# A change to a kernel

A Trainium2 kernel in raw Bass. Each change is traced through the code before it is run; then its result is given, and at the end why.

## The inputs

From the reference program:

~~~python
D_MODEL = 1024
BATCH = 1
SEQ = 256
DEPTH = 2
N_GROUPS = 4
GROUP_WIDTH = D_MODEL // N_GROUPS
D_MIX = N_GROUPS * GROUP_WIDTH
HEAD_DIM = 64
CHUNK = 64
EPS = 1e-6
MASK_VALUE = -1e30
MIN_POS = 1e-30
HA = GROUP_WIDTH // HEAD_DIM
DK_A = HEAD_DIM
DV_A = HEAD_DIM
HB = GROUP_WIDTH // HEAD_DIM
DK_B = HEAD_DIM // 2
DV_B = HEAD_DIM
GLA_GATE_RANK = 16
GLA_GATE_NORMALIZER = 16.0
HC = GROUP_WIDTH // HEAD_DIM
MLA_Q_RANK = 256
MLA_KV_RANK = 128
MLA_NOPE = 64
MLA_ROPE = 32
MLA_V = HEAD_DIM
ROPE_THETA = 10000.0
Q_BLOCK = 128
HD = GROUP_WIDTH // HEAD_DIM
DK_D = HEAD_DIM
DV_D = HEAD_DIM
GDN_CONV = 4
D_FF = 2816
FFN_CONV = 3
IN_SPLITS = (
    HA * DK_A, HA * DK_A, HA * DV_A, HA * DV_A,
    HB * DK_B, HB * DK_B, HB * DV_B, GLA_GATE_RANK, HB * DV_B,
    MLA_Q_RANK, MLA_KV_RANK, MLA_ROPE,
    HD * DK_D, HD * DK_D, HD * DV_D, HD, HD, HD * DV_D,
)
D_IN = sum(IN_SPLITS)
N_HEADS_A = 4
N_HEADS_B = 4
N_HEADS_C = 4
N_HEADS_D = 4
N_KV_D = 2
IDX_HEADS = 8
def setup_inputs(seed=0):
    out = dict(first_inputs(seed))
    for name, value in second_inputs(seed + 1).items():
        if name != "x":
            out[name + "_2"] = value
    return out
def setup_inputs(seed=0):
    import zlib
    import numpy as np
    out = dict(_drawn_inputs(seed))
    spreads = {}
    factors = {'lambda_k1_2': 4.733,
     'lambda_q2_2': 3.273,
     'lambda_k2_2': 3.541,
     'diff_subln_2': 46.564,
     'sinks_2': 32.013,
     'norm_post_mix_2': 4.28,
     'norm_pre_mlp_2': 4.3,
     'norm_post_mlp_2': 14.652,
     'b_forget_2': 26.36}
    for name, (base, spread) in spreads.items():
        noise = np.random.default_rng([zlib.crc32(name.encode()), seed]).standard_normal(out[name].shape)
        drawn = base * np.exp(spread * noise) if base else spread * noise
        out[name] = jnp.asarray(drawn.astype(out[name].dtype))
    for name, factor in factors.items():
        out[name] = (out[name] * factor).astype(out[name].dtype)
    return out
~~~

## The kernel

This version passes the check below. Parts that the changes do not touch are left out, as marked.

~~~python
from contextlib import ExitStack
import numpy as np
import concourse.bass as bass
from concourse import mybir
F32 = mybir.dt.float32
ALU = mybir.AluOpType
ACT = mybir.ActivationFunctionType
AX = mybir.AxisListType
P = 128
T = 256
NT = T // P
DM = 1024
# ... lines 13 to 15 left out
HD = 64
EPS = 1e-6
NEG = -1e30
LEVELS = (1, 2, 4, 8, 16, 32, 64, 128)
CHUNK = 64
# ... lines 21 to 24 left out
class Psum:
    def __init__(self, nc, ctx, banks):
        self.t = banks
        self.full = [ctx.enter_context(nc.semaphore(f"bank{b}_filled")) for b in range(8)]
        self.free = [ctx.enter_context(nc.semaphore(f"bank{b}_freed")) for b in range(8)]
# ... lines 30 to 40 left out
class LayerBanks:
    def __init__(self, psum, layer):
        self.psum, self.layer = psum, layer
    def place(self, name):
        return self.psum.at[self.layer, name]
    def claim(self, pe, name, bank=None):
        psum = self.psum
        assert (self.layer, name) not in psum.at, name
        b = psum.following() if bank is None else bank
        psum.uses[b] += 1
        psum.at[self.layer, name] = (b, psum.uses[b])
        if psum.uses[b] > 1:
            pe.wait_ge(psum.free[b], psum.uses[b] - 1)
        return psum.t[:, b, :]
# ... lines 55 to 60 left out
    def bank(self, name):
        return self.psum.t[:, self.place(name)[0], :]
    def pair(self, name, other):
        a, b = self.place(name)[0], self.place(other)[0]
        return self.psum.t[:, a:b + 1:b - a, 0:2 * P].rearrange("p g (a c) -> p g a c", c=P)
    def full_of(self, name):
        return self.psum.full[self.place(name)[0]]
    def filled(self, name):
        b, n = self.place(name)
        return self.psum.full[b], n
    def freed(self, name):
        assert (self.layer, name) not in self.psum.given_back, name
        self.psum.given_back.add((self.layer, name))
        return self.psum.free[self.place(name)[0]], 1
# ... lines 75 to 81 left out
class Signals:
    def __init__(self, nc, ctx, per_layer, earlier=None):
        shared = [n for n in per_layer if earlier and n in earlier.sem]
        self.sem = {n: earlier.sem[n] if n in shared else ctx.enter_context(nc.semaphore(n)) for n in per_layer}
# ... lines 86 to 89 left out
    def due(self, layer, name, n):
        return self.sem[name], self.base[name] + layer * self.per_layer[name] + n
# ... lines 92 to 94 left out
class Ring:
    def __init__(self, nc, ctx, entries, slots):
        self.t = slots
        self.full = [ctx.enter_context(nc.semaphore(f"slot{s}_filled")) for s in range(SLOTS)]
        self.free = [ctx.enter_context(nc.semaphore(f"slot{s}_freed")) for s in range(SLOTS)]
        self.taken = ctx.enter_context(nc.semaphore("slots_taken"))
        self.rounded = ctx.enter_context(nc.semaphore("panels_rounded"))
        self.subtracted = ctx.enter_context(nc.semaphore("panels_subtracted"))
# ... lines 103 to 109 left out
    def load(self, sp, n):
        name, source, k, c0, c1 = self.entries[n]
        if source is not None:
# ... lines 113 to 116 left out
            for rows, columns, part in parts_of(source):
                sp.dma_start(view[:, rows, columns], part).then_inc(self.full[n % SLOTS], 16)
# ... lines 119 to 135 left out
    def freed(self, name):
        return self.ring.free[self.number(name) % SLOTS], 1
# ... lines 138 to 143 left out
class Memory:
    def __init__(self, nc, ctx, tag, parts):
        with ExitStack() as plain:
            self.plain = {n: plain.enter_context(nc.sbuf_tensor(f"{tag}_{n}", [P, w], F32)) for n, w in parts.items()}
        self.other = {f"{tag}_{n}": ctx.enter_context(nc.sbuf_tensor(f"{tag}_{n}_rounded", [P, w], mybir.dt.float32r))
# ... lines 149 to 152 left out
    def rounded(self, ap):
        return bass.AP(tensor=self.other[ap.tensor.name], offset=ap.offset, ap=ap.ap)
def as_float32(ap):
    return ap.bitcast(F32)
# ... lines 157 to 162 left out
def firsts(a, c):
    return a.rearrange("p r (s c) -> p r s c", c=2 * c)[:, :, :, 0:c]
def seconds(a, c):
    return a.rearrange("p r (s c) -> p r s c", c=2 * c)[:, :, :, c:2 * c]
def packed(a, c):
    return a.rearrange("p r (s c) -> p r s c", c=c)
def shaped(ap, *shape):
    if len(shape) == 1:
        return ap
    names = "abcd"[:len(shape)]
    sizes = {n: s for n, s in zip(names[1:], shape[1:])}
    return ap.rearrange(f"p ({' '.join(names)}) -> p {' '.join(names)}", **sizes)
# ... lines 175 to 192 left out
    for name, part in parts.items():
        assert next(part, "over") == "over", name
TAIL_PANELS = 3
class Kit:
    def __init__(self, nc, ctx, x, columns, rounded, hT, mixT, ident, eps, stat, junk):
        self.nc = nc
        self.hi_and_lo = shaped(rounded(columns(0, 2 * KT * T)), 2, KT, T)
        self.x, self.columns, self.rounded, self.hT, self.mixT = x, columns, rounded, hT, mixT
        self.ident, self.eps, self.stat, self.junk = ident, eps, stat, junk
        self.used = []
        self.sems = {n: ctx.enter_context(nc.semaphore(n)) for n in (
# ... lines 204 to 206 left out
    def statistics_of_y(self, act, psum, event, t, names):
        A_, s, junk = self.nc.scalar.activation, self.stat, self.junk
        act.wait_ge(*psum.filled(names[0]))
        A_(junk, psum.bank(names[0]), ACT.Square, accum_out=s[:, t:t + 1]).then_inc(self.sems["y_squared"], 1)
# ... lines 211 to 214 left out
        A_(junk, psum.bank(names[1]), ACT.Square, accum_out=s[:, 4 + t:5 + t]).then_inc(self.sems["y_squared"], 1)
# ... lines 216 to 218 left out
        A_(s[:, 8 + t:9 + t], s[:, 6 + t:7 + t], ACT.Exp, scale=-0.5).then_inc(self.sems["y_rstd"], 1)
    def statistics_of_x(self, act, event, t, x_halves, spare):
        A_, s = self.nc.scalar.activation, self.stat
# ... lines 222 to 228 left out
        A_(s[:, 18 + t:19 + t], s[:, 16 + t:17 + t], ACT.Exp, scale=-0.5).then_inc(self.sems["rstd"], 1)
        act.drain()
        A_(spare[:, 2 * t + 1, :], self.x[:, t, 512:DM], ACT.Copy, scale=s[:, 18 + t:19 + t]).then_inc(self.sems["upper_scaled"], 1)
# ... lines 232 to 240 left out
    def round_upper_half(self, act, t):
        self.nc.scalar.activation(self.rounded(self.mixT[:, 4:8, t * P:(t + 1) * P]), self.hT[:, 4:8, t * P:(t + 1) * P],
                                  ACT.Copy).then_inc(self.sems["upper_rounded"], 1)
# ... lines 244 to 262 left out
        out, bank = self.hT[:, 0:4, t * P:(t + 1) * P], shaped(psum.bank(f"{name}_{t}0"), 4, P)
# ... lines 264 to 273 left out
        V, rounded, tokens = self.nc.vector, self.rounded, slice(t * P, (t + 1) * P)
# ... lines 275 to 282 left out
        V, rounded, tokens = self.nc.vector, self.rounded, slice(t * P, (t + 1) * P)
# ... lines 284 to 290 left out
    def mm(self, out, lhsT, rhs, start=True, stop=True):
        ins = self.nc.tensor.matmul(out, lhsT, rhs, start=start, stop=stop)
        if self.used:
            ins.then_inc(*self.used.pop(0))
        return ins
# ... lines 296 to 303 left out
        last = self.mm(out[:, 0:T], w[1], h[:, 0, :], False, False)
# ... lines 305 to 308 left out
        for freed in self.used:
# ... lines 310 to 326 left out
    def rows_by(self, pe, psum, ring, what, lhs, panel, t, after=None):
# ... lines 328 to 340 left out
    def down(self, pe, psum, ring, lhs, n_panels, wait_product, after):
        banks = [psum.claim(pe, f"y{i}") for i in range(4)]
        end = n_panels - 1
        def part(n, tiles):
# ... lines 345 to 376 left out
def shape_constants1():
# ... lines 378 to 387 left out
    pair = np.zeros((P, 2, P), np.float32)
# ... lines 389 to 405 left out
    row, col = i[:, None] % CHUNK, i[None, :CHUNK]
# ... lines 407 to 409 left out
    level = np.zeros((P, 7, CHUNK), np.float32)
# ... lines 411 to 417 left out
    spans, pairs, chosen = np.zeros((P, 9, P), np.float32), np.zeros((P, 5, P), np.float32), np.zeros((P, 5, CHUNK), np.float32)
    for n, half in enumerate(LEVELS[:-1]):
# ... lines 420 to 422 left out
        spans[:, n] = block & np.where(t_at >= half, (s_at >= half) & (s_at <= t_at), (s_at < half) & (s_at > t_at))
        if 1 < half < CHUNK:
            pairs[:, n - 1] = (s_ // half) == (t_ // half)
            chosen[:, n - 1] = np.eye(P, dtype=np.float32)[:, np.arange(P) % (2 * half) < half]
    spans[:, 7], spans[:, 8] = i[:, None] > i[None, :], i[:, None] <= i[None, :]
    put("spans", spans)
    put("pairs", pairs)
    put("chosen", chosen)
# ... lines 431 to 433 left out
def params1(a):
# ... lines 435 to 440 left out
    def rows(v):
        v = np.asarray(v)
        return np.broadcast_to(v, (P,) + v.shape)
# ... lines 444 to 463 left out
    return out
SIGNALS1 = {
    "o_sq": 3, "code": 1, "v_T": 2, "mla_sq": 1, "mla_c": 2, "mla_cn": 1, "rot_in": 2, "qT": 1, "kT": 2, "probs": 2, "PT": 3, "mla_v": 1, "l2_sq": 1,
    "g_ready": 1, "qk_norm": 1, "level_X": 5, "lmat": 1, "level_T": 5, "tok_D": 1, "uw": 3, "qe": 1, "state_D": 4, "v_new": 4, "mix_split": 5, "gT":
# ... lines 468 to 474 stand in the diff
UT = D_FF2 // P
IDX_HEADS = 8
TOPK = 64
# ... lines 478 to 516 left out
def params2(a):
# ... lines 518 to 523 left out
    def rows(v):
        v = np.asarray(v)
        return np.broadcast_to(v, (P,) + v.shape)
# ... lines 527 to 553 left out
def panels1(A, layer):
# ... lines 555 to 559 left out
    def rows_of(half, n):
        w = wout(512 * half, 512 * half + 512)
        return w[:, 2:6, :] if n else [(slice(0, 2), ALL, w[:, 0:2, :]), (slice(2, 4), ALL, w[:, 6:8, :])]
# ... lines 563 to 570 left out
    return f"{('gate', 'up')[j % 2]}{q}" if q < FT // 2 else f"down{j - FT + 2}"
def block1(nc, ctx, kit, banks, ring_all, A):
    rounded, hT, mixT = kit.rounded, kit.hT, kit.mixT
    buf = Area(kit.columns(FIELD1, FIELD1 + N_SMALL1), N_SMALL1)
# ... lines 575 to 580 stand in the diff
        return ring_all.of(f"1{layer}")
    def due_in(layer):
        return lambda name, n: S.due(layer, name, n)
    const = buf(N_CONST1 - N_CONST0)
    gain_rows = buf(DM)
    par = buf(DEPTH, N_COLS1)
    def C(name, rows=P):
        lo, hi = CONST1[name]
        return const[0:rows, lo - N_CONST0:hi - N_CONST0]
# ... lines 590 to 598 left out
    work = Area(kit.columns(2 * KT * T, FIELD1), FIELD1 - 2 * KT * T)
# ... lines 600 to 607 left out
    Tm, Um, NTm = (work(8, CHUNK) for _ in range(3))
    cth = shaped(work.tensor[:, at:work.at], 6, T)
    Xm = work(8, CHUNK)
    at = work.at
    lstr, lincT = (work(8, CHUNK) for _ in range(2))
# ... lines 613 to 628 left out
    for m, n_rows in (("B", 1), ("A", 2)):
        if m == "A":
            for_C = work.at
        g = G[m] = Group()
        g.name, g.R = m, n_rows
        g.q, g.k, g.lf = (work(n_rows, T) for _ in range(3))
        g.vT, g.gate = work(2, T), work(2, T)
# ... lines 636 to 654 stand in the diff
    vtokC = area(NT, GW)
    assert area.at <= 10 * T
    cn = cT
    area = Area(work.tensor[:, for_levels:], 8 * T)
# ... lines 659 to 661 left out
    PT = {(0, 0): area(4, P), (1, 0): turn(4, P), (1, 1): turn(4, P)}
    front, back = Area(kit.columns(2 * KT * T, BACK1), FT * T), Area(kit.columns(BACK1, FIELD1), FIELD1 - BACK1)
# ... lines 664 to 682 left out
    CHUNKS = [slice(0, CHUNK), slice(CHUNK, P)]
    def by_rows(g, l):
        return g.P[:, l % 2, :, :].rearrange("p (a g) c -> p g a c" if g.R == 2 else "p (g a) c -> p g a c", a=2)
    def by_chunk(a, n):
        return a.rearrange("p h (t c j) -> p h t c j", t=NT, j=CHUNK)[:, :, :, n, :]
    LEVEL_STEPS = len(LEVELS) + 3
# ... lines 689 to 710 left out
    def tensor(pe, layer, following):
        psum, ring, due = psum_of(layer), ring_of(layer), due_in(layer)
        mm, mm3, used = kit.mm, kit.mm3, kit.used
# ... lines 714 to 730 left out
        def project_first(n, beside=iter(())):
            psum.claim(pe, IN_USES[n][0])
            project_rows(n, slice(0, P), beside)
# ... lines 734 to 741 left out
        def project():
            read = []
            for n in range(FIRST):
                used.extend(read)
                last = project_rows(n, slice(P, T), project_ba(1) if n == FIRST - 1 else iter(()))
# ... lines 747 to 771 left out
        def head_norm(g, name, bank=None):
# ... lines 773 to 775 left out
        def gla(g, m):
# ... lines 777 to 782 left out
            pe.wait_ge(*due("log_f", m + 1))
            b = psum.claim(pe, g.name + "_lf")
            for t in range(NT):
                for r in range(g.R):
                    at = (t * g.R + r) * P
                    last = transpose(b[:, at:at + P], g.lf[:, r, t * P:(t + 1) * P])
            last.then_inc(psum.full_of(g.name + "_lf"), 1)
            pe.wait_ge(*due("v_T", m + 1))
            b = psum.claim(pe, g.name + "_vt")
            for t in range(NT):
                for p in range(2):
                    last = transpose(b[:, t * T + p * P:t * T + (p + 1) * P], g.vT[:, p, t * P:(t + 1) * P])
            last.then_inc(psum.full_of(g.name + "_vt"), 1)
# ... lines 796 to 815 stand in the diff
                    b = [psum.claim(pe, name, bank) for name, bank in zip(names, for_scores)]
                    if not l:
                        pe.wait_ge(*due("vtok", m + 1))
                    if l < n - 1:
                        c = LEVELS[l]
                        choice = kit.ident[:, 0:P:2] if c == 1 else kit.ident[:, 0:CHUNK] if c == CHUNK else chosen[:, l - 1, :]
                        for t in range(NT):
                            mm(b[0][CHUNK * t:CHUNK * (t + 1), 2 * P:4 * P], choice, g.vtok[:, t, :])
                    pe.wait_ge(*due("kq", n * m + l + 1))
                    for r in range(g.R):
                        for half in range(2):
                            rows, columns = slice(HD * half, HD * half + HD), slice(r, r + 1) if g.R == 2 else slice(0, 2)
                            last = mm(b[half][:, columns.start * P:columns.stop * P], g.K[rows, l % 2, r, :], g.Q[rows, l % 2, columns, :])
                            if r == g.R - 1:
                                last.then_inc(psum.full_of(names[half]), 1)
                if s >= 3:
                    l = s - 3
                    if l < n - 1:
                        pe.wait_ge(*due("masked", (n - 1) * m + l + 1))
                        vf = g.VF[:, l % 2, :]
                    else:
                        pe.wait_ge(*due("last_scores", m + 1))
                        vf = g.vtok[:, 0, :]
                    for h in range(4):
                        rows, p = slice(HD * (h % 2), HD * (h % 2) + HD), h // 2
                        out = seconds(o[:, p * T:(p + 1) * T].unsqueeze(1), LEVELS[l])[rows, 0]
                        last = mm(out, vf[:, HD * h:HD * h + HD], packed(g.P[:, l % 2, h:h + 1, :], LEVELS[l])[:, 0], False, False)
                    last.then_inc(S["weighed"], 1)
                    if l == n - 1:
                        nothing = mm(o[:, :], shaped(C("spans"), 9, P)[0:1, 0, :], shaped(C("spans"), 9, P)[0:1, 0:4, :], False, True)
                        nothing.then_inc(psum.full_of(g.name + "_o"), 1)
                        name = g.name + "_diagonal"
                        b = psum.claim(pe, name, for_span)
                        if g.R == 2:
                            last = mm(b[:, :], C("heads64"), g.qk[:, :, :])
                        else:
# ... lines 852 to 857 stand in the diff
            psum.let_go(held)
            yield
            yield
        def mla():
# ... lines 862 to 928 left out
        def gdn():
# ... lines 930 to 951 left out
            last.then_inc(psum.full_of("spans"), 1)
# ... lines 953 to 981 left out
            for n in range(1, 6):
# ... lines 983 to 985 left out
                pe.wait_ge(*due("level_U", n))
# ... lines 987 to 991 left out
            pe.wait_ge(*due("level_U", 6))
# ... lines 993 to 1112 left out
    def scalar(act, layer, prepare=None):
        psum, ring, due = psum_of(layer), ring_of(layer), due_in(layer)
        PAR = par_of(layer)
        A_ = nc.scalar.activation
        step = Chain(act, S["act"], layer * SIGNALS1["act"])
        def round_weights(*names):
            for name in names:
                raw = ring.wait(act, name)
                ring.wait_free(act, name + "_hi")
                A_(rounded(ring.view(name + "_hi")), raw, ACT.Copy).then_inc(ring_all.rounded, 1)
        def drain_bank(name, out, signal, rows=slice(0, P), part=slice(0, 512), func=ACT.Copy, scale=1.0):
            act.wait_ge(*psum.filled(name))
            A_(out, psum.bank(name)[rows, part], func, scale=scale).then_inc(*psum.freed(name))
            if signal:
                act.drain().then_inc(S[signal], 1)
        def post_norm(g, name):
# ... lines 1129 to 1134 left out
            A_(g.rs[:, :, :], g.rs[:, :, :], ACT.Exp, scale=-0.5).then_inc(S["o_rstd"], 1)
        def gla(g, m, step):
            if m == 0:
                act.wait_ge(*due("af_f", 1))
                A_(g.lf[:, :, :], g.lf[:, :, :], ACT.Ln)
                A_(g.spare, g.spare, ACT.Ln, scale=2.0 ** 40).then_inc(S["af_ln"], 1)
            else:
                act.wait_ge(*due("gk_abs", 1))
                step(A_(g.spare, g.spare, ACT.Exp, scale=-1.0))
# ... lines 1144 to 1161 stand in the diff
                    for half in range(2):
                        act.wait_ge(*psum.filled(f"{g.name}_scores{l}{half}"))
                    A_(by_rows(g, l), psum.pair(f"{g.name}_scores{l}0", f"{g.name}_scores{l}1"),
                       ACT.Copy).then_inc(*psum.freed(f"{g.name}_scores{l}0"))
                    act.drain().then_inc(*psum.freed(f"{g.name}_scores{l}1"))
                    act.drain().then_inc(S["last_scores"], 1)
# ... lines 1168 to 1172 left out
        def project():
# ... lines 1174 to 1189 left out
            drain_bank("a_g", a.gate[:, :, :], "gate_th", func=ACT.Tanh, scale=0.5)
# ... lines 1191 to 1197 left out
            A_(a.lf[:, :, :], shaped(psum.bank("a_f"), 2, T), ACT.Sigmoid)
# ... lines 1199 to 1202 left out
            drain_bank("a_i", a.vT[:, :, :], "v_T")
# ... lines 1204 to 1206 left out
            drain_bank("b_v", bb.vT[:, :, :], "v_T")
            yield
            drain_bank("code", code[0:16, :], "code", slice(0, 16), slice(0, T))
            yield
            yield
            drain_bank("c_q", cT[:, 0:2, :], "mla_c")
# ... lines 1213 to 1215 left out
            A_(cT[:, 2, :], psum.bank("c_kvr")[:, 0:T], ACT.Copy)
            A_(kr[64:96, :], psum.bank("c_kvr")[64:96, T:2 * T], ACT.Copy).then_inc(*psum.freed("c_kvr"))
# ... lines 1218 to 1220 left out
        def mla():
# ... lines 1222 to 1229 left out
            A_(crs[:, :, :], crs[:, :, :], ACT.Exp, scale=-0.5).then_inc(S["mla_rstd"], 1)
            yield
            yield
            for j in range(2):
                act.wait_ge(*psum.filled(f"qT{j}"))
                A_(qT[0:96, 2 * j:2 * j + 2, :], shaped(psum.bank(f"qT{j}"), 2, T)[0:96], ACT.Copy).then_inc(*psum.freed(f"qT{j}"))
                act.drain().then_inc(S["rot_in"], 1)
            drain_bank("c_v", vtokC[:, :, :], "mla_v")
# ... lines 1238 to 1247 left out
            for t in range(NT):
                for kt in range(t + 1):
                    drain_bank(f"c_pt{t}{kt}", PT[t, kt][:, :, :], "PT")
                yield
                yield
        def gdn(step):
# ... lines 1254 to 1266 left out
            A_(lrs[:, :, :], lrs[:, :, :], ACT.Exp, scale=-0.5).then_inc(S["l2_rstd"], 1)
            yield
            drain_bank("brow", erow[:, :, :], "erow", func=ACT.Exp)
            act.wait_ge(*due("b_small", 1))
            A_(sm["eb"][:, :, :], sm["b"][:, :, :], ACT.Exp)
            A_(sm["fd"][:, :, :], sm["bl"][:, :, :], ACT.Exp).then_inc(S["b_exp"], 1)
# ... lines 1273 to 1275 left out
            A_(lincT[:, :, :], lincT[:, :, :], ACT.Exp).then_inc(S["decays"], 1)
            yield
            yield
            drain_bank("nt", NTm[:, :, :], "nt")
            yield
            yield
            for n in range(1, 6):
                drain_bank(f"X{n}", Xm[:, :, :], "level_X")
                yield
                yield
            drain_bank("u", uD[:, :, :], "uw")
            for n in range(2):
                act.wait_ge(*psum.filled(f"w{n}"))
                A_(by_chunk(wT, n), shaped(psum.bank(f"w{n}")[:, 0:T], 2, NT, CHUNK), ACT.Copy).then_inc(*psum.freed(f"w{n}"))
# ... lines 1290 to 1305 left out
        A_(lb[:, 0:2 * DEPTH], lb[:, 0:2 * DEPTH], ACT.Exp).then_inc(S["lb_exp"], 1)
# ... lines 1307 to 1320 left out
        for j in range(FT + 1):
            if j < FT:
# ... lines 1323 to 1325 left out
                A_(gpad[:, j % 2, 2:2 + T], psum.bank(f"gate_{j}")[:, T:2 * T], ACT.Copy).then_inc(S["ff_gate"], 1)
                act.wait_ge(*psum.filled(f"up_{j}"))
                A_(gl[:, j, :], psum.bank(f"up_{j}")[:, T:2 * T], ACT.Copy).then_inc(S["ff_up"], 1)
                act.wait_ge(*due("ff_added", j + 1))
                A_(gcv[:, j % 2, 0, :], gpad[:, j % 2, 2:2 + T], ACT.Copy, scale=fw[:, j, 2:3]).then_inc(S["ff_scaled"], 1)
                if j < FT - 1:
                    round_weights(panel_at(j + 1))
            if j:
                act.wait_ge(*due("ff_prod", j))
                A_(rounded(gh[:, j - 1, :]), gcv[:, (j - 1) % 2, 2, :], ACT.Copy).then_inc(S["g_hi"], 1)
# ... lines 1336 to 1349 left out
    def vector(dve, layer, prepare=None):
        psum, ring, due = psum_of(layer), ring_of(layer), due_in(layer)
        PAR = par_of(layer)
        V = nc.vector
        step = Chain(dve, S["dve"], layer * SIGNALS1["dve"])
        def subtract_rounded(*names):
            for name in names:
                dve.wait_ge(*ring.rounded_by_act(name))
                V.tensor_tensor(rounded(ring.view(name)), ring.view(name), as_float32(rounded(ring.view(name + "_hi"))),
                                ALU.subtract).then_inc(ring_all.subtracted, 1)
        def split(hi, lo, a):
# ... lines 1361 to 1363 left out
            V.tensor_tensor(rounded(lo), a, as_float32(rounded(hi)), ALU.subtract)
# ... lines 1365 to 1376 left out
        def gla(g, m, step):
            if m:
                dve.wait_ge(*psum.filled("gk"))
                V.tensor_scalar(g.lf[:, 0, :], psum.bank("gk")[:, 0:T], PAR("b_gk"), None, ALU.add).then_inc(*psum.freed("gk"))
                dve.drain()
                dve.wait_ge(*psum.filled("c_kvr"))
                V.scalar_tensor_tensor(g.spare, g.lf, -1.0, g.lf, ALU.mult, ALU.max).then_inc(S["gk_abs"], 1)
                step(V.tensor_scalar(g.lf, g.lf, 0.0, None, ALU.min))
                yield
                dve.wait_ge(*due("gk_ln", 1))
                step(V.tensor_tensor(g.lf, g.lf, g.spare, ALU.subtract))
                V.tensor_scalar(g.lf, g.lf, 1.0 / 16.0, None, ALU.mult).then_inc(S["log_f"], 1)
            else:
                yield
                dve.wait_ge(*due("af_ln", 1))
                V.tensor_tensor(g.lf, g.spare, g.lf, ALU.add).then_inc(S["log_f"], 1)
            yield
            R = g.R
# ... lines 1395 to 1400 stand in the diff
            for s in range(LEVEL_STEPS):
                if 2 <= s < n + 1:
                    l = s - 2
                    if l >= 2:
                        dve.wait_ge(*due("weighed", n * m + l - 1))
                    mask = kit.ident if LEVELS[l] == 1 else C("heads64") if LEVELS[l] == CHUNK else pairs[:, l - 1, :]
                    names = [f"{g.name}_scores{l}{half}" for half in range(2)]
                    for name in names:
                        dve.wait_ge(*psum.filled(name))
                    V.tensor_tensor(by_rows(g, l), psum.pair(*names), mask.unsqueeze(1).unsqueeze(1).broadcast_to([P, 2, 2, P]),
                                    ALU.mult).then_inc(*psum.freed(names[1]))
                    V.tensor_copy(g.VF[:, l % 2, :], psum.bank(names[0])[:, 2 * P:4 * P]).then_inc(*psum.freed(names[0]))
# ... lines 1413 to 1421 stand in the diff
            dve.wait_ge(*psum.filled(name))
            V.tensor_tensor(g.oT, shaped(psum.bank(name), 2, T), g.vT, ALU.mult).then_inc(*psum.freed(name))
            dve.wait_ge(*psum.filled(g.name + "_o"))
            dve.drain()
# ... lines 1426 to 1431 left out
        def project(a, bb, lower, rest, step):
# ... lines 1433 to 1453 left out
            V.tensor_tensor(sm["x"], zb[:, :, 4:8], PAR("dt_bias").unsqueeze(1).broadcast_to([P, NT, 4]), ALU.add)
# ... lines 1455 to 1476 left out
            for r in range(2):
                V.tensor_scalar(a.k[:, r, :], a.k[:, r, :], rest[:, r:r + 1], None, ALU.mult)
                last = V.tensor_scalar(a.lf[:, r, :], a.lf[:, r, :], rest[:, r:r + 1], lower[:, r:r + 1], ALU.mult, ALU.add)
            step(last)
            step(V.tensor_scalar(a.spare, a.lf, 1e-30, 2.0 ** -40, ALU.max, ALU.min))
            V.tensor_scalar(a.lf, a.lf, 2.0 ** -40, None, ALU.max).then_inc(S["af_f"], 1)
# ... lines 1483 to 1489 left out
        def mla(step):
# ... lines 1491 to 1501 left out
            V.tensor_tensor(kT[64:96, :, :], rtmp[64:96, 1:2, :].broadcast_to([32, 4, T]),
                            rtmp[64:96, 2:3, :].broadcast_to([32, 4, T]), ALU.add).then_inc(S["kr_done"], 1)
# ... lines 1504 to 1510 left out
            for j in range(2):
                name = f"rot{j}"
                dve.wait_ge(*psum.filled(name))
                V.tensor_tensor(rtmp[0:96, 2 * j:2 * j + 2, :], shaped(psum.bank(name), 2, T)[0:96],
                                sin[0:96, :].unsqueeze(1).broadcast_to([96, 2, T]), ALU.mult).then_inc(*psum.freed(name))
# ... lines 1516 to 1518 left out
            for t in range(NT):
                n = P * (t + 1)
                of = Pr[t]
                for j, name in enumerate(("c_sc0",) if not t else ("c_sc10", "c_sc11")):
                    dve.wait_ge(*psum.filled(name))
                    heads = 512 // n
                    V.scalar_tensor_tensor(of[:, heads * j:heads * j + heads, :], shaped(psum.bank(name), heads, n), 96 ** -0.5,
                                           C("causal")[:, P - P * t:T].unsqueeze(1).broadcast_to([P, heads, n]), ALU.mult, ALU.add).then_inc(*psum.freed(name))
# ... lines 1527 to 1536 left out
            for t in range(NT):
# ... lines 1538 to 1542 left out
                V.tensor_tensor(rounded(mixT[:, 4:6, tokens]), o, as_float32(rounded(hT[:, 4:6, tokens])), ALU.subtract).then_inc(*psum.freed(f"c_o{t}"))
                dve.drain().then_inc(S["mix_split"], 1)
                yield
        def gdn(step):
# ... lines 1547 to 1576 left out
            dve.wait_ge(*psum.filled("spans"))
            spans = shaped(psum.bank("spans"), 8, CHUNK)
            V.tensor_tensor(lstr, spans, of_all(C("hide_strict")), ALU.add)
            V.tensor_tensor(lincT, spans, of_all(C("hide_incl")), ALU.add).then_inc(*psum.freed("spans"))
# ... lines 1581 to 1613 left out
            dve.drain().then_inc(S["level_U"], 1)
# ... lines 1615 to 1623 left out
            for n in range(1, 6):
# ... lines 1625 to 1628 left out
                if n < 5:
                    dve.wait_ge(*psum.filled(f"TX{n}"))
                    V.tensor_tensor(Tm, Tm, shaped(psum.bank(f"TX{n}"), 8, CHUNK), ALU.subtract).then_inc(*psum.freed(f"TX{n}"))
                    dve.drain().then_inc(S["level_T"], 1)
                dve.wait_ge(*psum.filled(f"UX{n}"))
                V.tensor_tensor(Um, Um, shaped(psum.bank(f"UX{n}"), 8, CHUNK), ALU.subtract).then_inc(*psum.freed(f"UX{n}"))
                dve.drain().then_inc(S["level_U"], 1)
# ... lines 1636 to 1638 left out
            for c in range(4):
                t, tok0 = c // 2, CHUNK * (c % 2)
                toks = slice(tok0, tok0 + CHUNK)
                for q in range(2):
# ... lines 1643 to 1646 left out
                    V.tensor_tensor(vn, un, shaped(psum.bank(name)[:, 0:P], 2, HD)[toks], ALU.subtract).then_inc(*psum.freed(name))
                dve.drain().then_inc(S["v_new"], 1)
                yield
                if c < 3:
                    name = f"su{c}"
                    dve.wait_ge(*psum.filled(name))
                    for q in range(2):
                        rows = slice(HD * q, HD * q + HD)
                        for hp in range(2):
                            last = V.scalar_tensor_tensor(SD[rows, c + 1, hp, :], SD[rows, c, hp, :], erow[rows, 2 * t + hp, tok0 + CHUNK - 1:tok0 + CHUNK],
# ... lines 1657 to 1662 left out
            for n in range(2):
# ... lines 1664 to 1666 left out
                V.tensor_tensor(by_chunk(oD.oT, n), by_chunk(oD.oT, n), shaped(psum.bank(name)[:, 0:T], 2, NT, CHUNK), ALU.add).then_inc(*psum.freed(name))
# ... lines 1668 to 1685 left out
                yield
        def split_h_in():
            for t in range(NT):
                kit.split_h_in(dve, 2 * layer, t, psum.filled(f"d_ba{t}"))
# ... lines 1690 to 1695 stand in the diff
        V.tensor_tensor(shaped(lb[:, 0:4], 2, DEPTH), lg, lb[:, 8:10].unsqueeze(2).broadcast_to([P, 2, DEPTH]),
                        ALU.subtract).then_inc(S["lb_max"], 1)
        dve.wait_ge(*due("lb_exp", 1))
        step(V.tensor_reduce(lb[:, 8:10], shaped(lb[:, 0:4], 2, DEPTH), AX.X, ALU.add))
# ... lines 1700 to 1725 left out
        def low_part(j):
            dve.wait_ge(*due("g_hi", j + 1))
            V.tensor_tensor(rounded(gl[:, j, :]), gcv[:, j % 2, 2, :], as_float32(rounded(gh[:, j, :])), ALU.subtract)
# ... lines 1729 to 1790 left out
def panels2(A, layer):
# ... lines 1792 to 1795 left out
    def columns(lo, hi):
# ... lines 1797 to 1821 left out
def block2(nc, ctx, kit, banks, ring_all, A, earlier, earlier_spare):
    rounded, hT, mixT, x = kit.rounded, kit.hT, kit.mixT, kit.x
    S = Signals(nc, ctx, SIGNALS2, earlier)
    const_in, small_in, positions_in, p_in, rows_in, tables_made, angles = (
        ctx.enter_context(nc.semaphore(f"b2_{n}")) for n in (
# ... lines 1827 to 1837 left out
    def C(name, rows=P):
        lo, hi = CONST2[name]
        return const[0:rows, lo:hi]
# ... lines 1841 to 1916 left out
    def tensor(pe, layer, following):
        psum, ring, due = psum_of(layer), ring_of(layer), due_in(layer)
        mm, mm3, used = kit.mm, kit.mm3, kit.used
# ... lines 1920 to 1928 left out
        def turn(i):
            name, _, width, tiles = ROPED[i]
            pe.wait_ge(*due("raw", i + 1))
            b = psum.claim(pe, name + "_rot")
            mm(b[:, 0:tiles * T], C(("rot64", "rot32")[width]), raw[:, i % 2, 0:tiles, :]).then_inc(psum.full_of(name + "_rot"), 1)
# ... lines 1934 to 1960 left out
        def project():
            waiting, read = [], []
            h = (rounded(mixT), rounded(hT))
            for n, (name, panel, kind, parts) in enumerate(IN_USES):
                if n == 0:
                    small = project_small(1)
                    for i in range(FIRST):
                        project_rows(i, slice(P, T), small if i else iter(())).then_inc(psum.full_of(IN_USES[i][0]), 1)
# ... lines 1969 to 2200 left out
    def scalar(act, layer):
        psum, ring, due = psum_of(layer), ring_of(layer), due_in(layer)
        A_ = nc.scalar.activation
        def round_weights(*names):
            for name in names:
                raw = ring.wait(act, name)
                ring.wait_free(act, name + "_hi")
                A_(rounded(ring.view(name + "_hi")), raw, ACT.Copy).then_inc(ring_all.rounded, 1)
        def drain_bank(name, out, signal, rows=slice(0, P), part=slice(0, 512)):
            act.wait_ge(*psum.filled(name))
            A_(out, psum.bank(name)[rows, part], ACT.Copy).then_inc(*psum.freed(name))
            act.drain().then_inc(S[signal], 1)
# ... lines 2213 to 2222 left out
        def project():
            yield
            for name, panel, kind, parts in IN_USES:
                if name in ROPED_AT:
# ... lines 2227 to 2230 left out
                    drain_bank(name, raw[:, i % 2, 0:tiles, :], "raw", part=slice(0, tiles * T))
                elif name in ("b_q", "b_k"):
                    drain_bank(name, qk[name], "copied")
                elif name in vtok:
                    drain_bank(name, vtok[name], "copied", part=slice(0, NT * parts[1]))
# ... lines 2236 to 2258 left out
        def turned_rows_of(i, t):
# ... lines 2260 to 2262 left out
            for kt in range(t + 1):
                drain_bank(f"{name}_pt{t}{kt}", PTs[i % 2][:, kt, :, t * P:(t + 1) * P], "PT")
        def attend(i):
# ... lines 2266 to 2274 left out
            if name == "c":
                drain_bank("c_o", oT, "c_oT")
# ... lines 2277 to 2282 left out
                A_(ors, ors, ACT.Exp, scale=-0.5).then_inc(S["o_rstd"], 1)
                yield
                yield
            else:
                drain_bank(name + "_o", qk[name + "_q"], "o_copied")
# ... lines 2288 to 2305 left out
        def turn_p():
            drain_bank("pT", pT_lo, "pT_in")
            yield
        act.wait_ge(*due("lam_sum", 1))
        A_(lam[:, 66:68], lam[:, 64:66], ACT.Exp).then_inc(S["lam_exp"], 1)
# ... lines 2311 to 2321 left out
        drain_bank("proj0", proj[:, 0, :], "proj_out")
# ... lines 2323 to 2326 left out
        drain_bank("proj1", proj[:, 1, :], "proj_out")
        round_weights("up1")
        for i in range(2, 4):
            drain_bank(f"proj{i}", proj[:, i, :], "proj_out")
        for c in range(UT // 2 + 1):
            if c < UT // 2:
                round_weights(f"up{c + 2}" if c + 2 < UT // 2 else f"down{c + 2 - UT // 2}")
                for half in range(2):
                    act.wait_ge(*psum.filled(f"ff{c}{half}"))
                    A_(gh[:, 2 * c + half, :], psum.bank(f"ff{c}{half}")[:, T:2 * T], ACT.Copy).then_inc(S["ff_half"], 1)
            if c:
                act.wait_ge(*due("ff_squared", c))
                A_(rounded(gh[:, 2 * c - 2:2 * c, :]), gl[:, 2 * c - 2:2 * c, :], ACT.Copy).then_inc(S["g_hi"], 1)
# ... lines 2340 to 2351 left out
        psum = psum_of(layer)
# ... lines 2353 to 2363 left out
    def vector(dve, layer):
        psum, ring, due = psum_of(layer), ring_of(layer), due_in(layer)
        PAR = par_of(layer)
        V = nc.vector
        def subtract_rounded(*names):
            for name in names:
                dve.wait_ge(*ring.rounded_by_act(name))
                V.tensor_tensor(rounded(ring.view(name)), ring.view(name), as_float32(rounded(ring.view(name + "_hi"))),
                                ALU.subtract).then_inc(ring_all.subtracted, 1)
# ... lines 2373 to 2394 left out
        def turn(i):
            name, out, width, tiles = ROPED[i]
            dve.wait_ge(*psum.filled(name + "_rot"))
            if i >= 2:
                dve.drain()
            sin = rope[:, width, 1:2, :].broadcast_to([P, tiles, T])
            V.tensor_tensor(turned[:, i % 2, 0:tiles, :], shaped(psum.bank(name + "_rot")[:, 0:tiles * T], tiles, T), sin,
                            ALU.mult).then_inc(*psum.freed(name + "_rot"))
            dve.wait_ge(*due("raw", i + 1))
            if not i:
                dve.wait_ge(tables_made, 1)
            V.tensor_tensor(out, raw[:, i % 2, 0:tiles, :], rope[:, width, 0:1, :].broadcast_to([P, tiles, T]), ALU.mult).then_inc(S["cosined"], 1)
            dve.drain()
            V.tensor_tensor(out, out, turned[:, i % 2, 0:tiles, :], ALU.add).then_inc(S["roped"], 1)
# ... lines 2409 to 2486 left out
        def forget():
# ... lines 2488 to 2491 left out
            V.tensor_tensor(fl["n"], fl["e"], fl["x"], ALU.subtract).then_inc(S["nlf"], 1)
# ... lines 2493 to 2549 left out
        def attend_d():
# ... lines 2551 to 2557 left out
            for t in range(NT):
# ... lines 2559 to 2563 left out
                V.tensor_tensor(rounded(mixT[:, 6:8, tokens]), o, as_float32(rounded(hT[:, 6:8, tokens])), ALU.subtract).then_inc(*psum.freed(f"d_o{t}"))
# ... lines 2565 to 2597 left out
        for c in range(UT // 2 + 1):
            if c < UT // 2:
                subtract_rounded(f"up{c + 2}" if c + 2 < UT // 2 else f"down{c + 2 - UT // 2}")
                for half in range(2):
                    part = gh[:, 2 * c + half, :]
                    dve.wait_ge(*due("ff_half", 2 * c + half + 1))
                    V.tensor_tensor(part, psum.bank(f"ff{c}{half}")[:, 0:T], part, ALU.add).then_inc(*psum.freed(f"ff{c}{half}"))
# ... lines 2605 to 2607 left out
            if c:
                dve.wait_ge(*due("g_hi", c))
                V.tensor_tensor(rounded(gl[:, 2 * c - 2:2 * c, :]), gl[:, 2 * c - 2:2 * c, :],
                                as_float32(rounded(gh[:, 2 * c - 2:2 * c, :])), ALU.subtract).then_inc(S["gT"], 1)
# ... lines 2612 to 2626 left out
        due, V = due_in(layer), nc.vector
# ... lines 2628 to 2651 left out
        for part in TWO_PI:
# ... lines 2653 to 2688 left out
def two_blocks(nc, A, out):
    with ExitStack() as ctx:
        x = shaped(ctx.enter_context(nc.sbuf_tensor("x_state", [P, NT * DM], F32))[:, :], NT, DM)
        memory = Memory(nc, ctx, "all", {
            "ring": SLOTS * KT * PANEL, "work": FIELD1, "rest": N_FIELD - FIELD1})
        def columns(lo, hi):
# ... lines 2695 to 2699 left out
        x_in = [ctx.enter_context(nc.semaphore(f"x_in{t}")) for t in range(NT)]
        x_out = ctx.enter_context(nc.semaphore("x_out"))
        ident_in = ctx.enter_context(nc.semaphore("ident_in"))
# ... lines 2703 to 2825 left out
~~~

## The check

Each version is built for the chip and then run in the instruction-level simulator with its race detector on. The run must end, and the outputs must be finite and agree with the reference within bounds. A version can fail by a data race, a semaphore race, a deadlock, NaN or inf, wrong values, a read of memory that it has not written, or a refusal by the build. The simulator fills memory that was never written with NaN and refuses most reads of bytes that still belong to an earlier tile.

## Change 1, to the kernel above

~~~diff
--- before.py
+++ after.py
@@ -468,7 +468,7 @@
     22, "oT_ready": 3, "o_rstd": 3, "af_f": 1, "af_ln": 1, "gk_abs": 1, "gk_ln": 1, "vtok": 2, "aq_tanh": 1, "af_sig": 1, "gate_th": 1, "bg_th": 1,
     "dz_th": 1, "mla_rstd": 1, "scores_max": 2, "exps": 2, "conv": 3, "conv_th": 3, "ba_in": 1, "ba_exp": 1, "conv_silu": 1, "l2_rstd": 1, "b_small":
     1, "b_exp": 1, "erow": 1, "hid": 1, "decays": 1, "nt": 1, "act": 2, "lb_max": 1, "lb_exp": 1, "ff_conv": 22, "ff_gate": 22, "ff_gelu": 22,
-    "kr_done": 1, "dve": 47, "log_f": 2, "lf_tok": 2, "e_ready": 16, "kq": 16, "masked": 14, "last_scores": 2, "weighed": 16, "level_U": 6,
+    "kr_done": 1, "dve": 47, "log_f": 2, "lf_tok": 2, "e_ready": 12, "lf_low": 2, "kq": 16, "masked": 14, "last_scores": 2, "weighed": 16, "level_U": 6,
     "ff_scaled": 22, "ff_prod": 22, "g_hi": 22, "ff_up": 22, "ff_added": 22,
 }
 D_FF2 = 4096
@@ -575,6 +575,7 @@
     S = Signals(nc, ctx, SIGNALS1)
     const_in, small_in, mla_in, rows_in = (
         ctx.enter_context(nc.semaphore(f"b1_{n}_in")) for n in ("constants", "columns", "mla_weights", "gain_rows"))
+    spans_rounded = ctx.enter_context(nc.semaphore("b1_spans_rounded"))
     def psum_of(layer):
         return banks.of(f"1{layer}")
     def ring_of(layer):
@@ -636,19 +637,19 @@
         g.qk = g.q
     g, bb_ = G["A"], G["B"]
     turn = Area(work.tensor[:, work.at:], work.width - work.at)
-    g.e, g.K, g.Q = turn(2, 2, T), turn(2, 2, P), turn(2, 2, P)
+    g.e, g.K, g.Q = turn(4, 2, T), turn(2, 2, P), turn(2, 2, P)
     g.spare = shaped(g.e.rearrange("p a b c -> p (a b c)")[:, 0:2 * T], 2, T)
     g.q_apart, g.qk, g.P, g.VF, g.vtok = g.q, turn(2, T), turn(2, 4, P), turn(2, GW), turn(NT, GW)
-    g.lf_tok = shaped(g.lf.rearrange("p a b -> p (a b)"), NT, 2 * P)
+    g.lf_tok, g.lf_low = shaped(g.lf.rearrange("p a b -> p (a b)"), NT, 2 * P), turn(NT, 2 * P)
     g.oT, g.sq, g.rs = g.k, g.lf, g.q
     turn.at = 0
     g = bb_
-    g.Q, g.e, g.K = turn(2, 2, P), turn(2, 1, T), turn(2, 1, P)
+    g.Q, g.e, g.K = turn(2, 2, P), turn(4, 1, T), turn(2, 1, P)
     whole = shaped(turn.tensor[:, 0:3 * 2 * T], 3, 2, T)
     g.oT, g.sq, g.rs = (whole[:, i] for i in range(3))
     turn.at = max(turn.at, 3 * 2 * T)
     g.q_apart, g.P, g.VF = turn(2, T), turn(2, 4, P), turn(2, GW)
-    g.lf_tok = shaped(g.lf.rearrange("p a b -> p (a b)"), NT, P)
+    g.lf_tok, g.lf_low = shaped(g.lf.rearrange("p a b -> p (a b)"), NT, P), turn(NT, P)
     g.spare, g.vtok = mixT[:, 4:5, :], hT[:, 4:6, :]
     area = Area(work.tensor[:, for_C:], work.width - for_C)
     qT, kT = area(4, T), area(4, T)
@@ -796,20 +797,24 @@
             yield
             for_o, for_span, *for_scores = held = psum.hold(4)
             for_scores.sort()
-            spans, chosen, n = shaped(C("spans"), 9, P), shaped(C("chosen"), 5, CHUNK), len(LEVELS)
+            spans, chosen, n = shaped(rounded(C("spans")), 9, P), shaped(C("chosen"), 5, CHUNK), len(LEVELS)
+            def span(pair, r):
+                name = f"{g.name}_span{pair}{r}"
+                b = psum.claim(pe, name, for_span)
+                for t in range(NT):
+                    levels = spans[:, 6:9:2, :] if pair == 3 and t else spans[:, 2 * pair:2 * pair + 2, :]
+                    out, columns = b[:, 2 * t * P:2 * (t + 1) * P], slice(r * P, (r + 1) * P)
+                    mm(out, rounded(g.lf_tok)[:, t, columns], levels, True, False)
+                    last = mm(out, rounded(g.lf_low)[:, t, columns], levels, False, True)
+                last.then_inc(psum.full_of(name), 1)
             for s in range(LEVEL_STEPS):
                 if s == 0:
-                    pe.wait_ge(*due("lf_tok", m + 1))
+                    pe.wait_ge(*due("lf_low", m + 1))
+                    pe.wait_ge(spans_rounded, 1)
                     o = psum.claim(pe, g.name + "_o", for_o)
                     mm(o[:, :], shaped(C("spans"), 9, P)[0:1, 0, :], shaped(C("spans"), 9, P)[0:1, 0:4, :], True, False)
-                if s < n:
-                    name = f"{g.name}_span{s}"
-                    b = psum.claim(pe, name, for_span)
-                    for r in range(g.R):
-                        for t in range(NT):
-                            last = mm(b[:, r * T + t * P:r * T + (t + 1) * P], g.lf_tok[:, t, r * P:(r + 1) * P],
-                                      spans[:, s + (t if s == n - 1 else 0), :])
-                    last.then_inc(psum.full_of(name), 1)
+                if s < n and not s % 2:
+                    span(s // 2, 0)
                 if 2 <= s < n + 2:
                     l = s - 2
                     names = [f"{g.name}_scores{l}{half}" for half in range(2)]
@@ -852,6 +857,8 @@
                             for p in range(2):
                                 last = mm(b[:, p * T:(p + 1) * T], C("to_pair")[:, p * P:(p + 1) * P], g.qk[:, 0, :])
                         last.then_inc(psum.full_of(name), 1)
+                if s < n and not s % 2 and g.R == 2:
+                    span(s // 2, 1)
                 yield
             yield
             head_norm(g, g.name + "_ss", for_scores[0])
@@ -1144,18 +1151,21 @@
                 A_(g.spare, g.spare, ACT.Ln, bias=C("ones")[:, 0:1]).then_inc(S["gk_ln"], 1)
             yield
             yield
-            drain_bank(g.name + "_lf", g.lf_tok[:, :, :], "lf_tok", part=slice(0, NT * g.R * P))
+            act.wait_ge(*psum.filled(g.name + "_lf"))
+            A_(rounded(g.lf_tok), shaped(psum.bank(g.name + "_lf")[:, 0:NT * g.R * P], NT, g.R * P), ACT.Copy).then_inc(S["lf_tok"], 1)
             drain_bank(g.name + "_vt", g.vtok[:, :, :], "vtok")
             yield
             n = len(LEVELS)
             for s in range(LEVEL_STEPS):
-                if s < n:
-                    if s >= 2:
-                        act.wait_ge(*due("kq", n * m + s - 1))
-                    name = f"{g.name}_span{s}"
-                    act.wait_ge(*psum.filled(name))
-                    A_(g.e[:, s % 2, :, :], shaped(psum.bank(name)[:, 0:g.R * T], g.R, T), ACT.Exp).then_inc(*psum.freed(name))
-                    act.drain().then_inc(S["e_ready"], 1)
+                if s < n and not s % 2:
+                    if s >= 4:
+                        act.wait_ge(*due("kq", n * m + s - 2))
+                    for r in range(g.R):
+                        name = f"{g.name}_span{s // 2}{r}"
+                        act.wait_ge(*psum.filled(name))
+                        A_(g.e[:, s % 4:s % 4 + 2, r, :].rearrange("p l (t c) -> p l t c", c=P),
+                           shaped(psum.bank(name), NT, 2, P).rearrange("p t l c -> p l t c"), ACT.Exp).then_inc(*psum.freed(name))
+                        act.drain().then_inc(S["e_ready"], 1)
                 if s == n + 1:
                     l = n - 1
                     act.wait_ge(*due("weighed", n * m + l - 1))
@@ -1395,6 +1405,10 @@
             if m:
                 step(V.tensor_tensor(g.q_apart, g.q.broadcast_to([P, 2, T]), C("apart").unsqueeze(2).broadcast_to([P, 2, T]), ALU.mult))
             V.tensor_tensor(g.qk, g.q, g.k, ALU.mult)
+            dve.wait_ge(*due("lf_tok", m + 1))
+            V.tensor_tensor(rounded(g.lf_low), shaped(psum.bank(g.name + "_lf")[:, 0:NT * R * P], NT, R * P),
+                            as_float32(rounded(g.lf_tok)), ALU.subtract).then_inc(*psum.freed(g.name + "_lf"))
+            dve.drain().then_inc(S["lf_low"], 1)
             yield
             n = len(LEVELS)
             pairs = shaped(C("pairs"), 5, P)
@@ -1413,9 +1427,9 @@
                     dve.drain().then_inc(S["masked"], 1)
                 if s < n:
                     c = LEVELS[s]
-                    dve.wait_ge(*due("e_ready", n * m + s + 1))
-                    V.tensor_tensor(packed(g.K[:, s % 2], c), firsts(g.e[:, s % 2], c), firsts(g.k, c), ALU.mult)
-                    last = V.tensor_tensor(packed(g.Q[:, s % 2], c), seconds(g.q_apart, c), seconds(g.e[:, s % 2], c).broadcast_to([P, 2, P // c, c]), ALU.mult)
+                    dve.wait_ge(*due("e_ready", n * m + R * (s // 2 + 1)))
+                    V.tensor_tensor(packed(g.K[:, s % 2], c), firsts(g.e[:, s % 4], c), firsts(g.k, c), ALU.mult)
+                    last = V.tensor_tensor(packed(g.Q[:, s % 2], c), seconds(g.q_apart, c), seconds(g.e[:, s % 4], c).broadcast_to([P, 2, P // c, c]), ALU.mult)
                     last.then_inc(S["kq"], 1)
                 yield
             name = g.name + "_diagonal"
@@ -1690,6 +1704,7 @@
                 yield
         if not layer:
             dve.wait_ge(const_in, 16)
+            V.tensor_copy(rounded(C("spans")), C("spans")).then_inc(spans_rounded, 1)
         a, bb = G["A"], G["B"]
         lg = shaped(PAR("lb_logits"), 2, DEPTH)
         step(V.tensor_reduce(lb[:, 8:10], lg, AX.X, ALU.max))
~~~

### Trace

1. The diff, hunk by hunk.
- SIGNALS1: `e_ready` 16 to 12, new `lf_low` 2.
- New semaphore `spans_rounded`.
- Layout: `g.e` gets 4 slots, new `g.lf_low` for A and B, both from `turn`.
- PE: `spans` through `rounded`; `span(pair, r)` does hi and lo matmuls in bank `for_span`; waits `lf_low` and `spans_rounded`; `span(s // 2, 0)` on even s.
- PE: `span(s // 2, 1)` at the end of even steps when `g.R == 2`.
- ACT: the `_lf` copy writes `rounded(g.lf_tok)`, increments `lf_tok`, no longer frees the bank; Exp per pair and row into `g.e[:, s % 4:s % 4 + 2, r, :]`.
- DVE: writes `lf_low`, frees the `_lf` bank, signals `lf_low`.
- DVE: new `e_ready` count, slot `s % 4`.
- DVE: in-place rounding of `C("spans")` at layer 0.

2. `e_ready` counts. A (m=0, R=2): 4 pairs x 2 rows = 8. B (m=1, R=1): 4. Total 12, as declared. DVE waits `n * m + R * (s // 2 + 1)`: A gives 2, 2, 4, ..., 8; B gives 9 at s=0, 10 at s=2, 12 at s=7. B's first increment is the ninth. Layer 1 adds base 12, which matches. `lf_low` gets one increment per group, waited as `m + 1`.

3. Overwrite of `g.e`. ACT at s=4 writes slots 0,1, read by DVE at steps 0 and 1. It waits `kq` at `n * m + 2`, the increment on the second multiply of DVE step 1. At s=6 it writes slots 2,3 and waits 4, the increment of step 3. At s=2 slots 2,3 are first written in this group. `g.spare` (A) is the first 512 columns of `g.e`, as before; its last reader is the `log_f` add, which precedes the `_lf` fill that ACT waits on.

4. Can the cycle PE, ACT, DVE lock? For A, PE s=0: `span(0,0)`, then `span(0,1)` claims `for_span` and waits for ACT's Exp r=0, which needs only the fill. PE s=2: `span(1,0)`, scores 0 (kq 1, needing `e_ready` 2, already reachable), then `span(1,1)`. PE s=4: `span(2,0)` waits the free of `span11`; ACT reads `span20` after kq 2, from DVE step 1. Scores 2 need kq 3: DVE step 2 needs scores 0 and `e_ready` 4, both earlier. `masked` 2 comes from DVE step 3, after scores 1 from PE s=3. `span(2,1)` follows. ACT s=6 waits kq 4 (DVE step 3). DVE step 6 needs `e_ready` 8, from `span(3,1)` at the end of PE s=6, whose waits are kq 5 and `masked` 4 (DVE steps 4, 5). No cycle. The diagonal claim at s=10 follows the freed `span31`.

5. `_lf` bank, now freed by DVE. DVE waits `lf_tok`, raised on completion of the ACT copy, so the two reads of the bank do not overlap, and the fill is ordered through ACT. ACT moves on to `_vt`, another bank. PE between the fill and `wait lf_low` claims `_vt` and holds four banks; whether `following()` could hand back the `_lf` bank is in omitted lines, but DVE's free depends only on `lf_tok`. DVE's wait on ACT is new in this segment; ACT's copy sits after two yields, DVE's subtract after two yields, the same depth, and PE's `_lf` fill needs `log_f`, issued earlier on DVE. The interleaving driver is left out.

6. `lf_tok` overlays `g.lf`. ACT writes it after the fill, so after PE's transposes read `g.lf`. PE reads both hi and lo after `lf_low`, a drain increment behind the subtract, which itself waited for ACT. `g.lf` lies in `work`, inside the `Memory` parts, so `rounded` has a twin. The later plain write as `g.sq` follows the `_o` fill.

7. Matmul shape and flags. Output `b[:, 2tP:2(t+1)P]` is 256 columns; rhs `[P, 2, P]` is 256. Both operands are float32r. Order: t=0 start, t=0 accumulate, t=1 start, t=1 accumulate. The Trainium skill, "PSUM — Partial Sum Buffer", states that a first matmul clears bits, not data, over the bank; t=0's group is finished by then, and its data stays. Pair 3: t=0 takes spans 6,7; t=1 takes `6:9:2` = 6,8. The old code used `s + t` only at s=7, giving 7 and 8. The bank layout (t, l, c) is rearranged to (l, t, c), matching `e[l, r, t*P+c]`.

8. Is `rounded(C("spans"))` defined? `const` comes from `kit.columns(FIELD1, ...)`, the `rest` part of `Memory`, whose twins are built from `parts`; the end of that comprehension is left out. The values are 0 and 1, so rounding leaves them unchanged.

9. In-place copy of spans. DVE writes after `const_in` 16. PE readers in `gla`, including the plain `shaped(C("spans"), 9, P)[0:1, 0, :]` matmul, come after `wait_ge(spans_rounded, 1)`. Input and output are the same elements, so the overlap is exact rather than shifted. Do other readers of `C("spans")` run earlier? `gdn` names a bank "spans"; its operand lines are left out, and it depends on DVE results issued after this copy, which stands at the head of the DVE program. The plain float32 read after a float32r write has the same bytes; both views alias the same address by the construction in `Memory.__init__`, as `mixT` is written through `rounded` and later used plainly as `g.spare`. The increment happens once; layer 1's wait for 1 is met by that same increment.

10. Space in `turn`, in columns. A: e 2048, K 512, Q 512, qk 512, P 1024, VF 512, vtok 512, lf_low 512 = 6144, up from 4608. B: Q 512, e 1024, K 256 = 1792, above 1536; q_apart 512, P 1024, VF 512, lf_low 256 = 4096, up from 3584. `work.width` is `FIELD1 - 2*KT*T`, and FIELD1 is left out, so the total cannot be formed. The feed-forward areas need 2 x 22 x 256 = 11264 columns or so in the same field; the extra 1536 is not shown to overflow.

11. Aliasing in `turn`. B's regions moved: q_apart 1792..2304, P 2304..3328, VF 3328..3840, lf_low 3840..4096. A: e 0..2048, K 2048, Q 2560, qk 3072, P 3584..4608, VF 4608, vtok 5120, lf_low 5632..6144. B's DVE writes (q_apart, lf_low) follow A's DVE work that waited for the `A_o` and diagonal fills, provided that work comes before B's use of `turn`, as the shared `turn` requires. B's ACT Exp follows a B span fill, behind A's matmuls on PE and B's `lf_low` on DVE, so behind A's DVE reads of e. B's `whole` 0..1536 no longer covers K (1536..1792). `PT[1, *]` take `turn` after B, now at 4096..5120 instead of 3584..4608, overlapping A's P and VF; ACT writes them after PE transposes in `mla`. The area from `for_C` (qT, kT, up to 10 T) also overlays A. The order of `mla` against `gla` A is left out; the old placement overlapped A's VF and vtok, used over the same span of A's steps. `for_levels` is defined in omitted lines.

12. Precision. hi plus lo carries `lf` to about twice the float32r precision, against exact 0/1 spans, accumulated in fp32, so the sums stay close to the float32 ones.

13. Weighing. Counts, slot reuse, bank flags and indices all close on printed lines. Open items are the space in `turn` (build refusal) and aliasing under unseen scheduling (race). The riskiest new access is ACT's overwrite of `g.e` slots at s=4 and 6, closed by `act.wait_ge(*due("kq", n * m + s - 2))`. The forecast is a pass.

Verdict before the run: it passes the check (chance of passing: 66 in 100).

### Result

The version read memory that it had not written, or went out of bounds.

~~~text
RuntimeError: Attempt to read data for sbuf tensor all_rest (id: 9) accessed memory that's potentially conflicting with
  - all_rest_rounded (line 148, 
~~~

## Trying a fix

The message says that a read through the plain tensor `all_rest` met bytes conflicting with `all_rest_rounded`; its line 148 belongs to that twin's allocation. The change's `V.tensor_copy(rounded(C("spans")), C("spans"))` writes the constant through the twin. Afterwards PE still reads it plainly in the two zero matmuls on `o`, `shaped(C("spans"), 9, P)[0:1, 0, :]` with `[0:1, 0:4, :]`. Step 9 took equal bytes for a legal read. Elsewhere the kernel reads a rounded result as `as_float32(rounded(...))`. A repair must give every reader after the copy that view, and leave the raw view to the copy's input. Changing `C` covers the printed readers and any left-out one, likely in `gdn`, without needing 1152 more columns; `gdn` gets the wait too.

~~~diff
--- before.py
+++ after.py
@@ -588,5 +588,8 @@
     def C(name, rows=P):
         lo, hi = CONST1[name]
-        return const[0:rows, lo - N_CONST0:hi - N_CONST0]
+        part = const[0:rows, lo - N_CONST0:hi - N_CONST0]
+        return as_float32(rounded(part)) if name == "spans" else part
+    spans_lo, spans_hi = CONST1["spans"]
+    spans_in = const[0:P, spans_lo - N_CONST0:spans_hi - N_CONST0]
     def par_of(layer):
         def PAR(name, i=None, n=1):
@@ -798,5 +801,5 @@
             for_o, for_span, *for_scores = held = psum.hold(4)
             for_scores.sort()
-            spans, chosen, n = shaped(rounded(C("spans")), 9, P), shaped(C("chosen"), 5, CHUNK), len(LEVELS)
+            spans, chosen, n = shaped(rounded(spans_in), 9, P), shaped(C("chosen"), 5, CHUNK), len(LEVELS)
             def span(pair, r):
                 name = f"{g.name}_span{pair}{r}"
@@ -935,4 +938,5 @@
                 yield
         def gdn():
+            pe.wait_ge(spans_rounded, 1)
             yield
             yield
@@ -1705,5 +1709,5 @@
         if not layer:
             dve.wait_ge(const_in, 16)
-            V.tensor_copy(rounded(C("spans")), C("spans")).then_inc(spans_rounded, 1)
+            V.tensor_copy(rounded(spans_in), spans_in).then_inc(spans_rounded, 1)
         a, bb = G["A"], G["B"]
         lg = shaped(PAR("lb_logits"), 2, DEPTH)
~~~

After the copy no printed read of the spans goes through `all_rest`: the float32r matmuls use the twin, and the zero matmuls use its float32 view. The copy's own input stays plain, as in `subtract_rounded`, which also overwrites its input through the twin. No space or count changes. The risks are a left-out reader that runs before the copy, a matmul that dislikes the float32 view, and a second fault that this one hid, such as aliasing in `turn`. A pass is likelier than not. Chance of passing: 71 in 100.

The patched version passed the check.

The pass, with no run on a chip, confirms the spans cause. The bytes, values and waits of the zero matmuls are unchanged, so the `C` edit only quiets the check. "must give every reader after the copy that view" is too wide: `span` reads the twin directly as float32r. The `gdn` hunk guessed at left-out lines, and no run tested its wait alone.

## Why change 1 failed

The message and the pass of the patched version point to the rule: the simulator refuses most reads under one tensor's name of bytes that were last written under an aliasing tensor's name. `rounded` swaps the tensor and keeps the offset and the access pattern, so equal addresses do not help. In the kernel before the change, no printed line wrote the spans under the twin. The printed plain reads are ordered behind the copy and the values are 0 and 1, so the fault reported is the tensor name of the read; no run on a chip is shown. The printed part of the message does not name the reading line, so a left-out reader of the spans may have been the one refused.

The trace in hindsight. Step 9 reached the exact line and closed it wrongly. Its support, that `mixT` "is written through `rounded` and later used plainly as `g.spare`", does not fit: `g.spare` is first written under the plain name by `V.scalar_tensor_tensor(g.spare, g.lf, -1.0, g.lf, ...)`, and only then read.

The change itself shows the convention in `as_float32(rounded(g.lf_tok))`. The `nothing` matmul at `l == n - 1` has the same read as the first zero matmul. Step 13 then ranked the `g.e` overwrite riskiest, a place that the patched version leaves untouched. The counts in steps 2 and 3 hold.

To carry over. When a change adds a write through an aliasing tensor (such as a float32r twin) to bytes that already have readers, list every later read of those bytes and check that each uses the name that wrote last. A semaphore that orders the read does not settle this.
